# A change to a kernel

A Trainium2 kernel in raw Bass. Each change is traced through the code before it is run; then its result is given, and at the end why.

## The inputs

From the reference program:

~~~python
D_MODEL = 1024
BATCH = 1
SEQ = 128
DEPTH = 1
DEC_BATCH = 1
DEC_SEQ = 1024
PAST_LEN = 128
GRID_W = 64
ML_HEADS = 4
ML_DK = 128
ML_DV = 128
ML_WIDTH = ML_HEADS * ML_DV
HG_HEADS = 4
HG_DK = 128
HG_DV = 128
HG_WIDTH = HG_HEADS * HG_DV
AT_HEADS = 8
AT_KV_HEADS = 2
AT_GROUP = AT_HEADS // AT_KV_HEADS
AT_HD = 64
AT_WIDTH = AT_HEADS * AT_HD
N_BRANCH = 3
BRANCH_W = ML_WIDTH
FFN_HIDDEN = -(-8 * D_MODEL // (3 * 256)) * 256
CHUNK = 64
Q_BLOCK = 128
ROPE_THETA = 10000.0
EPS = 1e-6
IN_SIZES = (ML_HEADS * ML_DK, ML_HEADS * ML_DK, ML_WIDTH, ML_WIDTH, 2 * 2 * ML_HEADS,
            HG_HEADS * HG_DK, 2 * HG_HEADS * HG_DK, HG_WIDTH, HG_WIDTH,
            AT_HEADS * AT_HD, AT_KV_HEADS * AT_HD, AT_KV_HEADS * AT_HD, N_BRANCH * D_MODEL)
IN_COLS = 2 * ML_HEADS * ML_DK + 2 * ML_WIDTH + 4 * ML_HEADS + 3 * HG_HEADS * HG_DK + 2 * HG_WIDTH + (AT_HEADS + 2 * AT_KV_HEADS) * AT_HD + N_BRANCH * D_MODEL
~~~

The reference program's inputs, by name, type and shape:

~~~text
x_prompt: float32 [1, 128, 1024]
x_sample: float32 [1, 1024, 1024]
c: float32 [1, 1024]
cache_k: float32 [1, 1, 128, 2, 64]
cache_v: float32 [1, 1, 128, 2, 64]
state_ml_C: float32 [1, 1, 2, 4, 128, 128]
state_ml_n: float32 [1, 1, 2, 4, 128]
state_ml_m: float32 [1, 1, 2, 4]
state_hg_S: float32 [1, 1, 2, 4, 128, 128]
c_ctx: float32 [1024]
w_ada: float32 [1, 1024, 6144]
b_ada: float32 [1, 6144]
norm1_g: float32 [1, 1024]
norm2_g: float32 [1, 1024]
w_in: float32 [1, 1024, 8464]
ml_gate_b: float32 [1, 2, 2, 4]
ml_norm_g: float32 [1, 512]
hg_lb_logits: float32 [1, 2, 512]
hg_norm_g: float32 [1, 512]
q_norm_g: float32 [1, 64]
k_norm_g: float32 [1, 64]
w_branch: float32 [1, 3, 512, 1024]
w_out: float32 [1, 1024, 1024]
w_ffn_in: float32 [1, 1024, 5632]
w_ffn_out: float32 [1, 2816, 1024]
final_g: float32 [1024]
~~~

## The kernel

This version passes the check below. Parts that the changes do not touch are left out, as marked.

~~~python
from contextlib import ExitStack
import concourse.bass as bass
import numpy as np
from concourse import mybir
F32 = mybir.dt.float32
F32R = mybir.dt.float32r
I32 = mybir.dt.int32
BF16 = mybir.dt.bfloat16
ALU = mybir.AluOpType
ACT = mybir.ActivationFunctionType
AX = mybir.AxisListType
P = 128
D = 1024
KD = D // P
CTX, LAT = 128, 1024
T = CTX + LAT
NT = T // P
# ... lines 18 to 34 left out
NFQ = len(FEAT)
# ... lines 36 to 41 left out
def three_passes(pe, out, lhs, rhs, first, last):
    for n, (a, b) in enumerate(HL):
# ... lines 44 to 89 left out
def columns(v, link, g, cols, n, done):
    b0 = 24 * n
    bias = g.vcol[:, b0:b0 + 16].unsqueeze(2).broadcast_to([P, 16, 2])
    link(v.tensor_tensor(g.mcol[:], cols.rearrange("p (t v) -> p t v", v=2), bias, ALU.add))
    link(v.tensor_scalar(g.mcol[:, 8:16, :], g.mcol[:, 8:16, :], 1.0, None, ALU.add))
    link(v.tensor_tensor(g.mod[:, 2 * n, :, :], g.mcol[:, 8:16, :],
                         g.vcol[:, 48 + 8 * n:56 + 8 * n].unsqueeze(2).broadcast_to([P, 8, 2]), ALU.mult))
    v.tensor_copy(g.mod[:, 2 * n + 1, :, :], g.mcol[:, 0:8, :]).then_inc(done, 1)
def front(nc, g):
# ... lines 99 to 104 left out
    with Phase(nc, "prj") as ph:
# ... lines 106 to 142 left out
        TB = NTB + 1
        NB = TB + NFQ
# ... lines 145 to 147 left out
        for b in range(NB):
# ... lines 149 to 166 left out
        def _(sp):
# ... lines 168 to 174 left out
            def weights(b):
                for s, u in enumerate(UW[b]):
# ... lines 177 to 198 left out
            for b in range(1, NB):
# ... lines 200 to 206 left out
                for a in BLOCKS.get(b, ()):
                    for s, u in enumerate(UA[a]):
# ... lines 209 to 232 left out
        def _(gp):
# ... lines 234 to 240 left out
            for n, (t0, nt) in enumerate(GROUPS):
                gp.wait_ge(squared, t0 + nt)
                gp.tensor_scalar(ms[:, t0:t0 + nt], ss[:, t0:t0 + nt], 1.0 / D, EPS, ALU.mult, ALU.add).then_inc(pool, 1)
# ... lines 244 to 251 left out
        def _(pe):
            def turn(n):
                gi_, k = n // KD, n % KD
                t0, nt = GROUPS[gi_]
                if k == 0:
                    pe.wait_ge(xs_done, t0 + nt)
                if n >= 4:
                    pe.wait_ge(h_full, n - 3)
                for i in range(nt):
                    mm = pe.transpose(ps[:, n % 4, i * P:(i + 1) * P], xt[:, t0 + i, k * P:(k + 1) * P], g.ident[:])
                mm.then_inc(turned, 1)
# ... lines 263 to 325 left out
            for n in range(16):
                turn(n)
# ... lines 328 to 330 left out
            for n in range(16, 20):
                turn(n)
            tile(0, 4)
            for n in range(20, 24):
                turn(n)
# ... lines 336 to 344 left out
            for b in range(3, TB):
                for i in range(NT):
                    tile(b, i)
                    for h, a in enumerate(BLOCKS.get(b, ())):
# ... lines 349 to 353 left out
            for b in range(TB, NB):
# ... lines 355 to 370 left out
        def _(act):
# ... lines 372 to 381 left out
            def hi(b):
# ... lines 383 to 385 left out
                for s, u in enumerate(UW[b]):
# ... lines 387 to 439 left out
            for b in range(TB, NB):
                f = b - TB
                if b + 1 < NB:
# ... lines 443 to 459 left out
        def _(v):
            link = Chain(v, dve)
            def lo(b):
                width = 4 * blk_width(b)
                for s, u in enumerate(UW[b]):
# ... lines 465 to 487 left out
            def rows_out(a):
# ... lines 489 to 491 left out
                v.tensor_tensor(grow[q:q + 2, :], ps[q:q + 2, 6, :], brow[q:q + 2, :], ALU.add).then_inc(sum_done, 1)
            def gates():
                for j in range(6):
                    ty, at = j % 2, slice(j // 2 * TH, j // 2 * TH + TH)
                    v.wait_ge(g_mm, j + 1)
                    v.tensor_scalar((gi, gf)[ty][:, at], ps[0:GR, 6 + ty, 0:TH], bias[:, ty:ty + 1], None, ALU.add).then_inc(g_taken, 1)
# ... lines 498 to 505 left out
                for d in range(2):
# ... lines 507 to 510 left out
                    link(v.tensor_tensor_scan(run(cum, 0, T), run(keep, 0, T), run(gf, 0, T), 0.0, ALU.mult, ALU.add))
                    link(v.tensor_tensor_scan(run(m, 0, CTX), run(gf, 0, CTX), run(gi, 0, CTX), 0.0, ALU.add, ALU.max))
                    link(v.tensor_tensor_scan(run(m, CTX, T), run(gf, CTX, T), run(gi, CTX, T), m0[at, :], ALU.add, ALU.max))
# ... lines 514 to 525 left out
                v.tensor_tensor(tiles(ws), tiles(u), wide(mp), ALU.add).then_inc(row_ws, 1)
                v.wait_ge(row_a, 1)
                v.tensor_tensor(tiles(wk), tiles(a), wide(ue), ALU.add).then_inc(row_wk, 1)
                link(v.tensor_copy(ctx_m[0:HEADS, :], m[0:HEADS, CTX - 1:CTX]))
                link(v.tensor_copy(ctx_m[32:GR, :], m[32:GR, 0:1]))
                v.tensor_tensor(dec[:], mp[:], ue[:], ALU.add).then_inc(ends, 1)
                v.tensor_scalar(nm[:], m, -1.0, None, ALU.mult).then_inc(row_m, 1)
            v.wait_ge(ident_done, 1)
            v.tensor_reduce(g.sel[:], g.ident[:].rearrange("p (j c) -> p c j", c=32)[:, 0:2, :], AX.X, ALU.add).then_inc(sel_done, 1)
# ... lines 535 to 564 left out
            for b in range(3, NB):
# ... lines 566 to 570 left out
                if b + 1 < NB:
# ... lines 572 to 600 left out
        self.at = {"PE": 0, "ACT": 0, "DVE": 0, "SP": 0}
# ... lines 602 to 604 left out
        self.at[who] = min(lo + n, most)
# ... lines 606 to 609 left out
        for j in self._next("SP", n, self.tiles):
# ... lines 611 to 670 left out
def mlstm(nc, g):
    io, ps = g.io, g.ps
    V1 = DK + 1
    SC, TR, CA, CB, YT, CT = range(6)
    OUT = (4, 0, 4)
    with Phase(nc, "mls") as ph:
# ... lines 677 to 703 left out
        def _(sp):
            gate = lambda h, lo, hi: g.gate_dram[h, lo:hi, :].rearrange("r t -> (r t)")
            def early(h):
# ... lines 707 to 711 left out
                for dst, src in ((ub[s][:].rearrange("p d t -> p (d t)"), gate(h, 0, 2).partition_broadcast(P)),
# ... lines 713 to 722 left out
            def late(h):
                if h:
                    sp.wait_ge(sem["omm"], 6 * h)
                sp.dma_start(wsb[:].rearrange("p d t -> p (d t)"), gate(h, 2, 4).partition_broadcast(P)).then_inc(sem["wsl"], 16)
# ... lines 727 to 731 left out
            with nc.allow_non_contiguous_dma(reason="one norm weight for a partition"):
# ... lines 733 to 765 left out
        def _(pe):
# ... lines 767 to 791 left out
            def out(h, n):
# ... lines 793 to 795 left out
                for d in range(2):
                    for j in range(3):
                        t = 3 * n + j
                        c = slice(t * P, t * P + P)
                        to = ps[:, OUT[n] + d, j * V1:j * V1 + V1]
                        mm = pe.matmul(to, ub[s][:, d, c], va[s][:, t, :], start=True, stop=t == 0)
                        if t:
                            mm = pe.matmul(to, wsb[:, d, c], st[:, d, t, :], start=False, stop=True)
# ... lines 804 to 908 left out
        def _(v):
            link = Chain(v, sem["dve"])
            QS = DK ** -0.5
            def work(h):
# ... lines 913 to 933 left out
                for n in groups:
                    for d in range(2):
# ... lines 936 to 942 left out
                        for j in order:
                            t = first + j
                            add = ps[:, (CA, CB)[m % 2], j * V1:j * V1 + V1]
                            nxt = t + 1 if d == 0 else t - 1
                            if t == 0:
                                ins = v.tensor_copy(st[:, d, 0, :], add)
                            elif 1 <= nxt < NT:
                                ins = v.scalar_tensor_tensor(out=st[:, d, nxt, :], in0=st[:, d, t, :],
                                                             scalar=decb[s][:, NT * d + t:NT * d + t + 1], in1=add,
                                                             op0=ALU.mult, op1=ALU.add)
# ... lines 953 to 960 left out
                for n in groups:
# ... lines 962 to 970 left out
                    for j in range(3):
                        ins = v.scalar_tensor_tensor(out=y[:, 3 * n + j, :], in0=o[1][:, j, 0:DK], scalar=den[:, 1, j:j + 1],
                                                     in1=y[:, 3 * n + j, :], op0=ALU.mult, op1=ALU.add)
# ... lines 974 to 977 left out
                    v.tensor_reduce(ss[:, three], sq[:], AX.X, ALU.add).then_inc(sem["ss"], 1)
# ... lines 979 to 988 left out
def hgrn(nc, g):
    io, ps = g.io, g.ps
    LEVELS = 8
    OUT = (4, 5, 6)
    with Phase(nc, "hgr") as ph:
# ... lines 994 to 1014 left out
        def taken(l, d):
# ... lines 1016 to 1019 left out
        def _(sp):
# ... lines 1021 to 1037 left out
            with nc.allow_non_contiguous_dma(reason="one norm weight for a partition"):
# ... lines 1039 to 1052 left out
        def _(gp):
            gp.memset(half[:], -0.5).then_inc(sem["const"], 1)
            gp.memset(ad[:], 0.0).then_inc(sem["const"], 1)
            for h in range(HEADS):
                gp.wait_ge(sem["pc"], 12 * h + 12)
                for b in range(4):
                    r = slice(32 * b, 32 * b + 32)
                    gp.tensor_tensor(am[r, :, r], ad[r, 0, :, :], ad[r, 1, :, :], ALU.add).then_inc(sem["diag"], 1)
# ... lines 1061 to 1069 left out
        def _(pe):
            def level(h, l, dirs=(0, 1)):
                s = h % 2
                for d in dirs:
# ... lines 1074 to 1076 left out
                    if l >= 2:
                        pe.wait_ge(sem["upd"], 14 * h + 2 * (l - 2) + d + 1)
                        pe.wait_ge(sem["pc"], 12 * h + taken(l - 2, d))
# ... lines 1080 to 1094 left out
            def work(h):
# ... lines 1096 to 1128 left out
                def turn(m):
                    n, d = m // 2, m % 2
                    first = 3 * n if d == 0 else 6 - 3 * n
                    if m < 2:
                        pe.wait_ge(sem["upd"], 14 * h + 12 + d + 1)
                        pe.wait_ge(sem["far"], 4 * h + 2)
                    else:
                        pe.wait_ge(sem["kte"], 6 * h + m - 1)
                    for j in range(3):
                        c = slice((first + j) * P, (first + j) * P + P)
                        mm = pe.transpose(ps[:, m % 2, j * P:j * P + P], kp[:, d, c], g.ident[:])
                    mm.then_inc(sem["ktm"], 1)
# ... lines 1141 to 1153 left out
                turn(0)
                turn(1)
                for m in range(6):
                    state(m)
                    if m < 4:
                        turn(m + 2)
# ... lines 1160 to 1186 left out
        def _(act):
# ... lines 1188 to 1193 left out
            def work(h):
                s = h % 2
                fill.store(act, 5)
                for d in range(2):
                    act.wait_ge(sem["lmm"], 16 * h + 12 + d + 1)
                    kb, qb = far_order(d)
                    for half_ in range(2):
                        at, to = 64 * half_ + 32 * kb, 64 * half_ + 32 * qb
                        ins = act.activation(am[at:at + 32, :, to:to + 32],
# ... lines 1203 to 1205 left out
                for d in range(2):
                    act.wait_ge(sem["lmm"], 16 * h + 14 + d + 1)
                    kb, qb = far_order(d)
                    rows, to = slice(64 * kb, 64 * kb + 64), slice(64 * qb, 64 * qb + 64)
                    act.activation(am[rows, 0:5, to], ps[rows, 2 + 2 * d, 0:320].rearrange("p (t c) -> p t c", c=64), ACT.Copy)
                    act.activation(am[rows, 5:NT, to], ps[rows, 3 + 2 * d, 0:256].rearrange("p (t c) -> p t c", c=64),
# ... lines 1212 to 1250 left out
        def _(v):
# ... lines 1252 to 1260 left out
            def work(h):
# ... lines 1262 to 1291 left out
                for n in range(3):
                    for d in range(2):
# ... lines 1294 to 1299 left out
                        for j in range(3) if d == 0 else (2, 1, 0):
                            t = first + j
                            add = ps[:, 2 + m % 2, j * P:j * P + P]
# ... lines 1303 to 1306 left out
                            if t == 0:
                                ins = v.tensor_copy(st[:, d, 0, :], add)
                            elif 1 <= nxt < NT:
                                ins = v.scalar_tensor_tensor(out=st[:, d, nxt, :], in0=st[:, d, t, :],
                                                             scalar=tot[7][:, d, t:t + 1], in1=add,
                                                             op0=ALU.mult, op1=ALU.add)
# ... lines 1313 to 1318 left out
                for n in range(3):
# ... lines 1320 to 1323 left out
                    v.tensor_reduce(ss[:, three], sq, AX.X, ALU.add).then_inc(sem["ss"], 1)
# ... lines 1325 to 1345 left out
def attention(nc, g):
# ... lines 1347 to 1353 left out
    with Phase(nc, "att") as ph:
# ... lines 1355 to 1385 left out
        names = ("load qload const knd kpow kout ktm kte qd qpow rope cpart qtm qte csmm cmx cex cptm cpte comm cdone "
                 "part s1 mx nm ptm pte s2 ex pv on yout kv dve mly mlw mlhi b0y1 b0y2 b0w b0yh b0wh b0yl b0wl b0mm b0ev b0out0 b0out1 b0out2 b1lo")
# ... lines 1388 to 1432 left out
        def _(gp):
# ... lines 1434 to 1441 left out
            def rope(n):
# ... lines 1443 to 1448 left out
                for e in range(2):
# ... lines 1450 to 1453 left out
                    gp.tensor_tensor(o[:, :, :, e], u1[:], u2[:], ALU.subtract if e == 0 else ALU.add).then_inc(sem["rope"], 1)
# ... lines 1455 to 1467 left out
        def _(pe):
# ... lines 1469 to 1493 left out
            for part in range(2):
                rows = (P, H1)[part]
                for kv in range(KV):
                    for t0, nt in ((0, 4), (4, 4), (8, 2)):
                        if n >= 6:
                            pe.wait_ge(sem["kte"], n - 5)
                        for t in range(nt):
                            mm = pe.transpose(ps[0:rows, n % 6, t * P:t * P + P],
                                              kpart[part][:, t0 + t, kv, :].bitcast(F32), g.ident[:])
# ... lines 1503 to 1552 left out
                    pe.wait_ge(sem["on"], n + 1)
# ... lines 1554 to 1559 left out
                pe.wait_ge(sem["on"], 2 * i + 1)
# ... lines 1561 to 1565 left out
            def group(i, kv, more):
# ... lines 1567 to 1569 left out
                if more:
                    if kv == 0:
                        pe.wait_ge(sem["part"], 2 * i + 2)
                    else:
                        pe.wait_ge(sem["part"], 2 * i + 3)
# ... lines 1575 to 1592 left out
            pe.wait_ge(sem["part"], 1)
# ... lines 1594 to 1609 left out
        def _(act):
# ... lines 1611 to 1636 left out
            for n in range(12):
                act.wait_ge(sem["ktm"], n + 1)
                part, kv, (t0, nt) = n // 6, n // 3 % 2, ((0, 4), (4, 4), (8, 2))[n % 3]
                rows = (P, H1)[part]
                act.activation(kt[part][0:rows, kv, t0 * P:(t0 + nt) * P], ps[0:rows, n % 6, 0:nt * P], ACT.Copy).then_inc(sem["kte"], 1)
# ... lines 1642 to 1708 left out
        def _(v):
# ... lines 1710 to 1725 left out
            v.tensor_reduce(kss[:], flat(k2[:]), AX.X, ALU.add).then_inc(sem["knd"], 1)
            v.wait_ge(sem["knd"], 2)
            v.tensor_scalar(kms[:], kss[:], 1.0 / HD, EPS, ALU.mult, ALU.add).then_inc(sem["knd"], 1)
            gq = grow[:, 0, :].rearrange("p (d e) -> p d e", e=2)
            for c, (e, t) in enumerate(((0, 0), (1, 1), (0, 1), (1, 0))):
# ... lines 1731 to 1740 left out
            for e in range(2):
                link(v.tensor_tensor(r1[:], x[:, :, :, :, 0], w(e), ALU.mult))
                link(v.tensor_tensor(r2[:], x[:, :, :, :, 1], w(1 - e), ALU.mult))
                link(v.tensor_tensor(o[:, :, :, :, e], r1[:], r2[:], ALU.subtract if e == 0 else ALU.add))
# ... lines 1745 to 1754 left out
            def norm_a(n):
# ... lines 1756 to 1758 left out
                v.tensor_reduce(qss[:], q2[:], AX.X, ALU.add).then_inc(sem["qd"], 1)
                v.wait_ge(sem["qd"], 4 * n + 2)
                v.tensor_scalar(qms[:], qss[:], 1.0 / HD, EPS, ALU.mult, ALU.add).then_inc(sem["qd"], 1)
# ... lines 1762 to 1766 left out
            def split(kv, done):
                x = qr[:].rearrange("p (a k) d -> p k a d", k=KV)[:, kv]
                link(v.tensor_copy(qpart[kv][:, :, 1:H1], x))
                v.tensor_tensor(qpart[kv][:, :, H1:H2], x, qpart[kv][:, :, 1:H1].bitcast(F32), ALU.subtract).then_inc(done, 1)
# ... lines 1771 to 1785 left out
            split(0, sem["part"])
            split(1, sem["part"])
# ... lines 1788 to 1797 left out
            v.sem_inc(sem["on"], 1)
# ... lines 1799 to 1807 left out
                                ALU.mult).then_inc(sem["on"], 1)
            def ahead(kv):
                if kv == 0:
                    return
                for k in range(4):
                    v.wait_ge(sem["mlhi"], k + 1)
                    v.tensor_tensor(g.ys0[:, 4 + k, :], g.ys0[:, 4 + k, :].bitcast(F32), g.ys0[:, k, :].bitcast(F32),
                                    ALU.subtract).then_inc(sem["b1lo"], 1)
                for b in range(2):
                    v.wait_ge(sem["mlhi"], 5 + b)
                    v.tensor_tensor(g.wt[:, 2 + b, :], g.wraw[:, 2048 * b:2048 * b + 2048], g.wt[:, b, :].bitcast(F32),
                                    ALU.subtract).then_inc(sem["b1lo"], 1)
            def tile(i, more, more2):
                for kv in range(KV):
                    if more:
                        if kv == 0:
                            v.wait_ge(sem["rope"], 6 * i + 12)
                            v.wait_ge(sem["ptm"], use(i, 0))
                        else:
                            v.wait_ge(sem["ptm"], use(i, 3))
                        split(kv, sem["part"])
                    else:
                        ahead(kv)
                    if kv == 0 or more:
                        for a in range(G):
                            shift(2 * i + kv + 1, 1 - kv, a)
                            if kv and more2 and a == 1:
                                norm_a(i + 3)
                            if kv and more2 and a == 2:
                                norm_b(i + 3, qtab[:, bass.ds(i + 2, 1)].rearrange("p a c d -> p (a c) d"))
                    normed(2 * i + kv, kv)
            for a in range(G):
                shift(0, 0, a)
            with v.Fori(0, 6) as i:
                link.loop(i, 4)
                tile(i, True, True)
            link.end(6)
            tile(6, True, False)
            tile(7, False, False)
def branch_tile(pe, ps, t, ws, y, banks=None, thirds=range(3)):
    ws = [x.rearrange("p (k n) -> p k n", k=4) for x in ws]
    banks = banks or [3 * (t % 2) + c for c in range(3)]
    for c in thirds:
        for k in range(4):
            mm = three_passes(pe, ps[:, banks[c], 0:TH], [x[:, k, t % 4 * P:t % 4 * P + P] for x in ws],
                              [y[:, 4 * b + k, c * TH:(c + 1) * TH] for b in range(2)], k == 0, k == 3)
    return mm
def blend(nc, g):
    io, ps = g.io, g.ps
    KB, NB = 4, 3
    with Phase(nc, "mrg") as ph:
        wide = g.zb[:, 0:8 * T].rearrange("p (k t) -> p k t", t=T)
        ys = [None, g.ys0[:], wide]
        spare = g.ys0[:].rearrange("p k t -> p (k t)")
        raw = [g.wraw[:, 2048 * s:2048 * s + 2048] for s in range(2)]
        quarter = [g.wraw[:, D * i:D * i + D] for i in range(4)]
        w = [[g.wt[:, 2 * n + s, :] for s in range(2)] for n in range(2)]
        wo = [[spare[:, 2 * D * k + D * n:2 * D * k + D * n + D] for n in range(2)] for k in range(4)]
        wo += [[g.wt[:, 2 * n + (k - 4) // 2, k % 2 * D:k % 2 * D + D] for n in range(2)] for k in range(4, KD)]
        bg = [g.xf[:, i, :] for i in range(4)]
        part = [g.xf[:, 4 + i, :] for i in range(2)]
        done = [g.xf[:, 6 + i, :] for i in range(2)]
        g1 = g.zf[:, 8 * T:8 * T + 2 * D].rearrange("p (a n) -> p a n", a=2)
        h = [wide, g.xb]
        g.h = h
        free = g.merged[:].rearrange("p k t -> p (k t)")
        xin, x1, xs, hm = ([free[:, (2 * n + i) * D:(2 * n + i + 1) * D] for i in range(2)] for n in range(4))
        hm = [x.rearrange("p (k n) -> p k n", k=KD) for x in hm]
        junk = free[:, 8 * D:9 * D]
        ss, ms, rstd = (ph.sb(n, [P, NT]) for n in ("ss", "ms", "rstd"))
        half = ph.sb("half", [P, 1])
        y_in = [ph.sem(f"y_in{k}") for k in range(KB)]
        w_in = [ph.sem(f"w_in{i}") for i in range(2)]
        done_in = [ph.sem(f"done_in{i}") for i in range(2)]
        bg_in = [ph.sem(f"bg_in{i}") for i in range(4)]
        wo_in = [ph.sem(f"wo_in{i}") for i in range(4)]
        x_in = [ph.sem(f"x_in{i}") for i in range(2)]
        x_out = [ph.sem(f"x_out{i}") for i in range(2)]
        y_hi, y_lo, w_hi, w_lo, wo_hi, wo_lo = (ph.sem(n) for n in ("y_hi", "y_lo", "w_hi", "w_lo", "wo_hi", "wo_lo"))
        mm_done, taken, bg_sig, summed, m_hi, m_lo = (ph.sem(n) for n in ("mm_done", "taken", "bg_sig", "summed", "m_hi", "m_lo"))
        dve, g_in, o_mm, gated, x1_done, squared = (ph.sem(n) for n in ("dve", "g_in", "o_mm", "gated", "x1_done", "squared"))
        pool, rstd_done, xs_done, turned = (ph.sem(n) for n in ("pool", "rstd_done", "xs_done", "turned"))
# ... lines 1890 to 1901 stand in the diff
                sp.dma_start(ys[2][:, KB + k, :].bitcast(F32), g.y_dram[r:r + P, :]).then_inc(y_in[k], 16)
            def weight(s):
                sp.dma_start(raw[s], io["w_branch"][3 + s]).then_inc(w_in[s], 16)
            for i in range(3):
                stored(i)
            branch(0)
# ... lines 1908 to 1925 stand in the diff
            sp.wait_ge(wo_lo, KD)
            for s in range(2):
                sp.dma_start(raw[s], io["w_ffn_in"][s]).then_inc(ahead, 16)
            for i in range(2, NT):
                sp.wait_ge(x1_done, i - 1)
                sp.dma_start(xin[i % 2], io["x_sample"][i * P - P:i * P, :]).then_inc(x_in[i % 2], 16)
            sp.wait_ge(ahead, 32)
        @block.gpsimd
        def _(gp):
            gp.memset(half[:], -0.5).then_inc(pool, 1)
# ... lines 1936 to 1942 stand in the diff
                gp.tensor_scalar(ms[:, i:i + 1], ss[:, i:i + 1], 1.0 / D, EPS, ALU.mult, ALU.add).then_inc(pool, 1)
                gp.wait_ge(pool, i + 2)
                gp.tensor_tensor(rstd[:, i:i + 1], ms[:, i:i + 1], half[:], ALU.pow).then_inc(rstd_done, 1)
        @block.scalar
        def _(act):
            def branch_hi(n, k):
                act.wait_ge(y_in[k], 16)
                act.activation(ys[n][:, k, :], ys[n][:, KB + k, :].bitcast(F32), ACT.Copy).then_inc(y_hi, 1)
            def weight_hi(n, s):
                act.wait_ge(w_in[s], 16)
                act.wait_ge(mm_done, 4 + 4 * s)
                act.activation(w[0][s], raw[s], ACT.Copy).then_inc(w_hi, 1)
            def out_hi(k):
                act.wait_ge(wo_in[k % 4], 16 * (k // 4) + 16)
                act.wait_ge(mm_done, 8 if k < 4 else 12 if k < 6 else 16)
                act.activation(wo[k][0], quarter[k % 4], ACT.Copy).then_inc(wo_hi, 1)
            def merged_hi(k):
                act.wait_ge(summed, k + 1)
                act.wait_ge(mm_done, 16)
                act.activation(h[0][:, k, :], g.merged[:, k, :], ACT.Copy).then_inc(m_hi, 1)
            def gate(m):
                act.wait_ge(bg_in[m % 4], 16 * (m // 4) + 16)
# ... lines 1965 to 1975 stand in the diff
                        if t >= 6:
                            weight_hi(n + 1, t - 6)
                    else:
                        if t < 4:
                            out_hi(t)
                        if t in (5, 6):
                            out_hi(t - 1)
            merged_hi(0)
            merged_hi(1)
            out_hi(6)
            merged_hi(2)
            out_hi(7)
            for k in range(3, KD):
                merged_hi(k)
            def square(i):
                act.wait_ge(x1_done, i + 1)
                act.dma_start(g.x1_dram[i * P:i * P + P, :], x1[i % 2]).then_inc(x_out[i % 2], 16)
                if i:
                    act.wait_ge(squared, i)
                act.activation(junk, x1[i % 2], ACT.Square, accum_out=ss[:, i:i + 1]).then_inc(squared, 1)
                act.wait_ge(rstd_done, i + 1)
                if i >= 2:
                    act.wait_ge(turned, i - 1)
                act.activation(xs[i % 2], x1[i % 2], ACT.Copy, scale=rstd[:, i:i + 1]).then_inc(xs_done, 1)
            def split(i):
                act.wait_ge(h_full, i + 1)
                act.activation(h[0][:, :, i * P:i * P + P], hm[i % 2][:], ACT.Copy).then_inc(h_hi, 1)
            for i in range(NT):
                square(i)
                if i:
                    split(i - 1)
            act.wait_ge(ahead, 32)
            act.wait_ge(o_mm, NT)
            act.activation(g.wt[:, 0, :], raw[0], ACT.Copy).then_inc(next_hi, 1)
            split(NT - 1)
            act.wait_ge(x_out[0], 16 * 5)
            act.wait_ge(x_out[1], 16 * 4)
        @block.vector
        def _(v):
            link = Chain(v, dve)
            def branch_lo(n, k):
                x = ys[n]
                v.wait_ge(y_hi, k + 1)
                v.tensor_tensor(x[:, KB + k, :], x[:, KB + k, :].bitcast(F32), x[:, k, :].bitcast(F32), ALU.subtract).then_inc(y_lo, 1)
            def weight_lo(n, s):
                v.wait_ge(w_hi, s + 1)
                v.tensor_tensor(w[1][s], raw[s], w[0][s].bitcast(F32), ALU.subtract).then_inc(w_lo, 1)
            def out_lo(k):
                v.wait_ge(wo_hi, k + 1)
                v.tensor_tensor(wo[k][1], quarter[k % 4], wo[k][0].bitcast(F32), ALU.subtract).then_inc(wo_lo, 1)
            def merged_lo(k):
                v.wait_ge(m_hi, k + 1)
                if k == 4:
                    v.wait_ge(summed, KD)
                v.tensor_tensor(h[1][:, k, :], g.merged[:, k, :], h[0][:, k, :].bitcast(F32), ALU.subtract).then_inc(m_lo, 1)
            for n in (1, 2):
# ... lines 2032 to 2046 stand in the diff
                    else:
                        v.tensor_tensor(to, ps[:, 3 * (t % 2):3 * (t % 2) + 3, 0:TH], by, ALU.mult).then_inc(taken, 1)
# ... lines 2049 to 2055 stand in the diff
                    if n < 2:
                        if 2 <= t < 6:
                            branch_lo(n + 1, t - 2)
                        if t == 6:
                            weight_lo(n + 1, 0)
                    else:
                        if t < 4:
                            out_lo(t)
                        if t in (5, 6):
                            out_lo(t - 1)
            merged_lo(1)
            out_lo(6)
            merged_lo(2)
            out_lo(7)
            for k in range(3, KD):
                merged_lo(k)
            v.wait_ge(g_in, 32)
            v.wait_ge(m_lo, KD)
            def residual(i):
                who = min(i, 1)
                v.wait_ge(o_mm, i + 1)
                if i >= 2:
                    v.wait_ge(x_out[i % 2], 16 * (i // 2))
                    v.wait_ge(xs_done, i - 1)
                v.tensor_tensor(x1[i % 2].rearrange("p (a n) -> p a n", a=2), ps[:, 2 * (i % 2):2 * (i % 2) + 2, :],
                                g1[:, who, :].rearrange("p (a n) -> p a n", a=2), ALU.mult).then_inc(gated, 1)
                v.wait_ge(gated, i + 1)
                v.wait_ge(x_in[i % 2], 16 * (i // 2) + 16)
                v.tensor_tensor(x1[i % 2], x1[i % 2], xin[i % 2], ALU.add).then_inc(x1_done, 1)
            def modulated(i):
                who = min(i, 1)
                col = lambda c: g.mod[:, c, :, who:who + 1].broadcast_to([P, KD, P])
                if i >= 2:
                    v.wait_ge(h_lo, i - 1)
                v.wait_ge(turned, i + 1)
                v.tensor_tensor(hm[i % 2], ps[:, 4 + 2 * (i % 2):6 + 2 * (i % 2), :].rearrange("p a (k n) -> p (a k) n", n=P),
                                col(2), ALU.mult).then_inc(scaled, 1)
                v.wait_ge(scaled, i + 1)
                v.tensor_tensor(hm[i % 2], hm[i % 2], col(3), ALU.add).then_inc(h_full, 1)
            def split(i):
                v.wait_ge(h_hi, i + 1)
                v.tensor_tensor(h[1][:, :, i * P:i * P + P], hm[i % 2], h[0][:, :, i * P:i * P + P].bitcast(F32),
                                ALU.subtract).then_inc(h_lo, 1)
            for i in range(NT):
                residual(i)
                if i >= 1:
                    modulated(i - 1)
                if i >= 2:
                    split(i - 2)
            split(NT - 2)
            v.wait_ge(next_hi, 1)
            v.tensor_tensor(g.wt[:, 2, :], raw[0], g.wt[:, 0, :].bitcast(F32), ALU.subtract)
            modulated(NT - 1)
            split(NT - 1)
        @block.tensor
        def _(pe):
            for m in range(16):
                n, t, s = 1 + m // 8, m % 8, m % 8 // 4
                if n == 2 and t == 0:
                    pe.wait_ge(y_lo, KB)
                if n == 2 and t % 4 == 0:
                    pe.wait_ge(w_lo, s + 1)
                if m == 0:
                    pe.sem_inc(mm_done, 1)
# ... lines 2120 to 2130 stand in the diff
                if i >= 2:
                    pe.wait_ge(scaled, i - 1)
                for k in range(KD):
                    mm = pe.transpose(ps[:, 4 + 2 * (i % 2) + k // 4, k % 4 * P:k % 4 * P + P], xs[i % 2][:, k * P:k * P + P],
                                      g.ident[:])
                mm.then_inc(turned, 1)
            def out(i, k):
                for n in range(2):
                    mm = three_passes(pe, ps[:, 2 * (i % 2) + n, :], [x[:, k, i * P:i * P + P] for x in h],
# ... lines 2140 to 2146 stand in the diff
                out(0, k)
# ... lines 2148 to 2159 stand in the diff
    with Phase(nc, "ffn") as ph:
        raw, raw1 = g.wraw[:, 0:UNIT], g.wraw[:, UNIT:2 * UNIT]
        w = [[g.wt[:, 2 * n + i, :].rearrange("p (k n) -> p k n", k=KD) for i in range(2)] for n in range(2)]
        spare, spare_f = g.ys0[:].rearrange("p k t -> p (k t)"), g.yf[:].rearrange("p t d -> p (t d)")
        a = [[spare[:, (2 * n + i) * T:(2 * n + i + 1) * T] for i in range(2)] for n in range(2)]
        ow = [[spare[:, 4 * T + (2 * n + i) * D:4 * T + (2 * n + i + 1) * D] for i in range(2)] for n in range(2)]
        gate, oraw = g.zf[:, 8 * T:9 * T], g.zf[:, 9 * T:9 * T + D]
        g2 = [spare_f[:, 4 * T + 4 * D:8 * T], g.hole[:, 0:512]]
        pw = [g.wrawr[:, UNIT + n * D:UNIT + n * D + D] for n in range(2)]
        pw_last = [g.wt[:, 2 * n, 0:D] for n in range(2)]
        fg, g2p = g.wraw[:, 0:D], g.wraw[:, D:2 * D]
        xp, junk = g.wtf[:, 0, D:2 * D], g.wtf[:, 2, D:2 * D]
        ss, ms, rstd = (ph.sb(n, [P, NT]) for n in ("ss", "ms", "rstd"))
        half = ph.sb("half", [P, 1])
        pool, mean_done = ph.sem("pool"), ph.sem("mean_done")
        w_in, o_in = ph.sem("w_in"), ph.sem("o_in")
        w_hi, w_lo, p_hi, p_lo, o_gated, o_hi, o_lo = (ph.sem(n) for n in ("w_hi", "w_lo", "p_hi", "p_lo", "o_gated", "o_hi", "o_lo"))
        gu_mm, silu, prod, a_hi, a_lo = (ph.sem(n) for n in ("gu_mm", "silu", "prod", "a_hi", "a_lo"))
        out_mm, added, cleared, x1_in, g2_in, last_in = (ph.sem(n) for n in ("out_mm", "added", "cleared", "x1_in", "g2_in", "last_in"))
        prompt, squared, rstd_done, y_done, y_out = (ph.sem(n) for n in ("prompt", "squared", "rstd_done", "y_done", "y_out"))
        GATE, UP, OUT = 0, 3, 6
        L, LS = NH - 1, 1
        LATE = (0, 3, 1, 4)
        block = ph.block()
        @block.sync
        def _(sp):
            def load(j):
                sp.wait_ge(w_lo, j)
                sp.dma_start(raw, io["w_ffn_in"][bass.ds(j, 1)].rearrange("a p n -> (a p) n")).then_inc(w_in, 16)
            def load_out(j):
                sp.wait_ge(o_lo, j)
                sp.dma_start(oraw, io["w_ffn_out"][bass.ds(j * P, P), :]).then_inc(o_in, 16)
            sp.sem_inc(w_in, 32)
            sp.dma_start(oraw, io["w_ffn_out"][0:P, :]).then_inc(o_in, 16)
            for n in range(2):
                sp.dma_start(g2[n], g.gate_rows[1, D + 512 * n:D + 512 * n + 512].partition_broadcast(P)).then_inc(g2_in, 16)
            for i in range(0, LAT // P, 4):
                sp.dma_start(g.acc[:, 1 + i:5 + i, :],
                             g.x1_dram[P + i * P:P + (i + 4) * P, :].rearrange("(t p) d -> p t d", p=P)).then_inc(x1_in, 16)
            with sp.Fori(0, NH - 2) as i:
                load(i + 2)
                load_out(i + 1)
            sp.wait_ge(o_lo, L)
            sp.dma_start(oraw, io["w_ffn_out"][L * P:L * P + P, :]).then_inc(o_in, 16)
            sp.wait_ge(w_lo, NH)
            sp.dma_start(g2p, g.gate_rows[0, D:2 * D].partition_broadcast(P)).then_inc(last_in, 16)
            sp.dma_start(fg, io["final_g"].partition_broadcast(P)).then_inc(last_in, 16)
            sp.wait_ge(gu_mm, 6 * L)
            sp.dma_start(xp, g.x1_dram[0:P, :]).then_inc(last_in, 16)
            for i in range(NT):
                sp.wait_ge(y_done, i + 1)
                dst = g.outs["y_sample"][i * P - P:i * P, :] if i else g.outs["y_prompt"]
                sp.dma_start(dst, g.acc[:, i, :]).then_inc(y_out, 16)
            sp.wait_ge(y_out, 16 * NT)
        @block.gpsimd
        def _(gp):
            gp.memset(g.acc[:, 0, :], 0.0).then_inc(cleared, 1)
            gp.memset(half[:], -0.5).then_inc(pool, 1)
            gp.wait_ge(pool, 1)
            for i in range(NT):
                gp.wait_ge(mean_done, i + 1)
                gp.tensor_tensor(rstd[:, i:i + 1], ms[:, i:i + 1], half[:], ALU.pow).then_inc(rstd_done, 1)
        @block.scalar
        def _(act):
            act.sem_inc(silu, 3)
            def w_split(j, s, first=False):
                act.wait_ge(w_in, 16 * j + 16)
                if not first:
                    act.wait_ge(gu_mm, 6 * j - 6)
                act.activation(w[0][s].rearrange("p k n -> p (k n)"), raw1 if first else raw, ACT.Copy).then_inc(w_hi, 1)
            def gated(j, t, n, first=False):
                act.wait_ge(gu_mm, 6 * j + n + 1)
                if not first:
                    act.wait_ge(a_lo, 3 * j + t - 2)
                act.activation(gate[:, t * TH:t * TH + TH], ps[:, GATE + t, 0:TH], ACT.Silu).then_inc(silu, 1)
            def a_split(j, s, t):
                act.wait_ge(prod, 3 * j + t + 4)
                act.activation(a[0][s][:, t * TH:t * TH + TH], gate[:, t * TH:t * TH + TH], ACT.Copy).then_inc(a_hi, 1)
            def prompt_hi(j, s, into, first=False):
                act.wait_ge(o_in, 16 * j + 16)
# ... lines 2240 to 2243 left out
                act.activation(into, oraw, ACT.Copy).then_inc(p_hi, 1)
# ... lines 2245 to 2286 left out
        def _(v):
# ... lines 2288 to 2293 left out
            def add(n, u, bank):
                dst = g.acc[:, u // 2, u % 2 * 512:u % 2 * 512 + 512]
                v.wait_ge(out_mm, n + u + 1)
                v.tensor_tensor(dst, dst, ps[:, bank, :], ALU.add).then_inc(added, 1)
            def adds(j, us):
                for u in us:
                    add(18 * j, u, OUT + u % 2)
# ... lines 2301 to 2309 left out
            def times_up(j, t, n):
# ... lines 2311 to 2313 left out
                v.tensor_tensor(gate[:, r], gate[:, r], ps[:, UP + t, 0:TH], ALU.mult).then_inc(prod, 1)
            def a_split(j, s, t):
                r = slice(t * TH, t * TH + TH)
                v.wait_ge(a_hi, 3 * j + t + 1)
                v.tensor_tensor(a[1][s][:, r], gate[:, r], a[0][s][:, r].bitcast(F32), ALU.subtract).then_inc(a_lo, 1)
# ... lines 2319 to 2344 left out
            def last_add(u):
                add(18 * (L - 1), u, OUT + u % 2 if u < 9 else LATE[(u - 9) % 4])
            def residual():
# ... lines 2348 to 2351 left out
                v.tensor_tensor(g.acc[:, 0, :], g.acc[:, 0, :], xp, ALU.add).then_inc(prompt, 2)
# ... lines 2353 to 2503 left out
        with nc.sbuf_tensor("xf", [P, KD, T], F32) as g.xf:
# ... lines 2505 to 2516 left out
def lay_out(i):
    w_in = np.asarray(i["w_in"])[0]
    o = {}
    at = {}
    pos = 0
    for name, n in (("mq", 512), ("mk", 512), ("mv", 512), ("mo", 512), ("mg", 16), ("hq", 512), ("hf", 1024),
                    ("hi", 512), ("hg", 512), ("aq", 512), ("ak", 128), ("av", 128), ("bg", 3072)):
        at[name] = w_in[:, pos:pos + n]
# ... lines 2525 to 2528 left out
    last = np.concatenate([at["ak"], at["av"], at["mg"]], axis=1)
# ... lines 2530 to 2534 left out
    o["w_fill"] = np.concatenate([units(feat, P)[list(FILLED)], units(at["bg"], P), units(wb[0], HALF)[0:2]])
# ... lines 2536 to 2596 left out
~~~

## The check

Each version is built for the chip and then run in the instruction-level simulator with its race detector on. The run must end, and the outputs must be finite and agree with the reference within bounds. A version can fail by a data race, a semaphore race, a deadlock, NaN or inf, wrong values, a read of memory that it has not written, or a refusal by the build. The simulator fills memory that was never written with NaN and refuses most reads of bytes that still belong to an earlier tile.

## Change 1, to the kernel above

~~~diff
--- before.py
+++ after.py
@@ -1890,12 +1890,15 @@
         scaled, h_full, h_hi, h_lo = (ph.sem(n) for n in ("scaled", "h_full", "h_hi", "h_lo"))
         ahead, next_hi = ph.sem("ahead"), ph.sem("next_hi")
         APART = (6, 7, 2)
+        GATES = [(n, t) for t in range(4) for n in range(2)] + [(1, t) for t in range(4, 8)]
+        GATES += [(2, t) for t in range(4)] + [(n, t) for t in range(4, 8) for n in (0, 2)]
+        place = {x: i for i, x in enumerate(GATES)}
         block = ph.block()
         @block.sync
         def _(sp):
             def stored(i):
                 if i >= 2:
-                    sp.wait_ge(taken, 2 * i - 3)
+                    sp.wait_ge(taken, place[0, i - 2] + 1)
                 sp.dma_start(done[i % 2], g.b0_dram[i * P:i * P + P, :]).then_inc(done_in[i % 2], 16)
             def branch(k):
                 r = (2 * KB + k) * P
@@ -1908,18 +1911,18 @@
             stored(3)
             branch(1)
             branch(2)
-            stored(4)
             branch(3)
             weight(0)
+            weight(1)
+            stored(4)
             stored(5)
-            weight(1)
-            stored(6)
             for who in range(2):
                 sp.dma_start(g1[:, who, :], g.gate_rows[who, 0:D].partition_broadcast(P)).then_inc(g_in, 16)
-            stored(7)
             for k in range(KD):
                 sp.wait_ge(w_lo if k < 4 else wo_lo, 1 + k // 2 if k < 4 else k - 3)
                 sp.dma_start(quarter[k % 4], io["w_out"][k * P:k * P + P, :]).then_inc(wo_in[k % 4], 16)
+            stored(6)
+            stored(7)
             sp.wait_ge(m_lo, KD)
             sp.dma_start(xin[0], io["x_prompt"]).then_inc(x_in[0], 16)
             sp.dma_start(xin[1], io["x_sample"][0:P, :]).then_inc(x_in[1], 16)
@@ -1936,7 +1939,7 @@
             for n in range(8 * NB):
                 if n >= 4:
                     gp.wait_ge(taken, n - 3)
-                r = (n if n >= 16 else n // 2 + 8 * (n % 2)) * P
+                r = (8 * GATES[n][0] + GATES[n][1]) * P
                 gp.dma_start(bg[n % 4], g.bg_dram[r:r + P, :]).then_inc(bg_in[n % 4], 16)
             for i in range(NT):
                 gp.wait_ge(squared, i + 1)
@@ -1965,11 +1968,9 @@
                 act.activation(bg[m % 4], bg[m % 4], ACT.Sigmoid).then_inc(bg_sig, 1)
             for n in (1, 2):
                 for t in range(8):
-                    if n == 1:
-                        gate(2 * t)
-                        gate(2 * t + 1)
-                    else:
-                        gate(16 + t)
+                    if t < 4 if n == 1 else t >= 4:
+                        gate(place[0, t])
+                    gate(place[n, t])
                     if n < 2:
                         if 2 <= t < 6:
                             branch_hi(n + 1, t - 2)
@@ -2032,15 +2033,20 @@
                 for t in range(8):
                     if n == 2 and t == 0:
                         weight_lo(2, 1)
-                    m = 2 * t + 1 if n == 1 else 16 + t
+                    m = place[n, t]
                     into = g.merged[:, t, :]
-                    if n == 1:
+                    if t < 4 if n == 1 else t >= 4:
+                        at = place[0, t]
                         v.wait_ge(done_in[t % 2], 16 * (t // 2) + 16)
-                        v.wait_ge(bg_sig, m)
-                        v.tensor_tensor(into, done[t % 2], bg[(m - 1) % 4], ALU.mult).then_inc(taken, 1)
+                        v.wait_ge(bg_sig, at + 1)
+                        to = into if n == 1 else done[t % 2]
+                        v.tensor_tensor(to, done[t % 2], bg[at % 4], ALU.mult).then_inc(taken, 1)
+                        if n == 2:
+                            v.wait_ge(taken, at + 1)
+                            link(v.tensor_tensor(into, into, to, ALU.add))
                     v.wait_ge(mm_done, 8 * (n - 1) + t + 1)
                     v.wait_ge(bg_sig, m + 1)
-                    to, by = (x.rearrange("p (a n) -> p a n", a=3) for x in (part[t % 2], bg[m % 4]))
+                    to, by = (x.rearrange("p (a n) -> p a n", a=3) for x in (into if n == 1 and t >= 4 else part[t % 2], bg[m % 4]))
                     if n == 1 and t == 2:
                         v.tensor_tensor(to[:, 0:2], ps[:, APART[0]:APART[0] + 2, 0:TH], by[:, 0:2], ALU.mult)
                         v.tensor_tensor(to[:, 2], ps[:, APART[2], 0:TH], by[:, 2], ALU.mult).then_inc(taken, 1)
@@ -2049,7 +2055,7 @@
                     if n == 2 and t == 7:
                         merged_lo(0)
                     v.wait_ge(taken, m + 1)
-                    if n == 1:
+                    if n == 1 and t < 4:
                         link(v.tensor_tensor(into, into, part[t % 2], ALU.add))
                     if n == 2:
                         v.tensor_tensor(into, into, part[t % 2], ALU.add).then_inc(summed, 1)
@@ -2120,11 +2126,11 @@
                     continue
                 if m == 2:
                     branch_tile(pe, ps, t, [x[s] for x in w], ys[n], APART, range(2))
-                    pe.wait_ge(taken, 2)
+                    pe.wait_ge(taken, place[1, 0] + 1)
                     branch_tile(pe, ps, t, [x[s] for x in w], ys[n], APART, range(2, 3)).then_inc(mm_done, 1)
                     continue
                 if m > 2:
-                    pe.wait_ge(taken, 2 * m - 2 if m < 10 else m + 7)
+                    pe.wait_ge(taken, place[1 + (m - 2) // 8, (m - 2) % 8] + 1)
                 branch_tile(pe, ps, t, [x[s] for x in w], ys[n]).then_inc(mm_done, 1)
             def turn(i):
                 pe.wait_ge(xs_done, i + 1)
@@ -2140,7 +2146,7 @@
                                       [x[:, 512 * n:512 * n + 512] for x in wo[k]], k == 0, k == KD - 1)
                 if k == KD - 1:
                     mm.then_inc(o_mm, 1)
-            pe.wait_ge(taken, 8 * NB - 1)
+            pe.wait_ge(taken, place[2, 6] + 1)
             for k in range(KD):
                 pe.wait_ge(m_lo, k + 1)
                 pe.wait_ge(wo_lo, k + 1)
@@ -2148,12 +2154,12 @@
                 if k == 0:
                     pe.wait_ge(taken, 8 * NB)
                 out(1, k)
-            turn(0)
             for i in range(2, NT):
                 pe.wait_ge(gated, i - 1)
                 for k in range(KD):
                     out(i, k)
-                turn(i - 1)
+                turn(i - 2)
+            turn(NT - 2)
             turn(NT - 1)
 def ffn(nc, g):
     io, ps = g.io, g.ps
~~~

### Trace

1. Hunks in order.
 - Setup: adds `GATES` and `place`, 24 entries.
 - SP `stored`: new `taken` threshold for refilling `done[i % 2]`.
 - SP order: `weight(1)` moves up, and `stored(6)`, `stored(7)` move below the `quarter` loads.
 - Pool: the row of `g.bg_dram` loaded into `bg[n % 4]`.
 - ACT: the order of `gate`.
 - DVE: branch 0 of tiles 4 to 7 moves into pass n=2. It is multiplied in place in `done[t % 2]`, then added to `merged`. Pass n=1 of those tiles writes `merged` directly.
 - PE: `taken` thresholds in the branch products and before `out(0, k)`, and `turn` runs one step later.

2. Numbers of `place`: (0,t)=2t and (1,t)=2t+1 for t<4; (1,4..7)=8..11; (2,0..3)=12..15; (0,4..7)=16,18,20,22; (2,4..7)=17,19,21,23. DVE increments `taken` once per product. Pass n=1 gives 1..8 for tiles 0 to 3 and 9..12 for tiles 4 to 7. Pass n=2 gives 13..16, then 17/18, 19/20, 21/22, 23/24. So `taken` equals place+1 after each product.

3. Do Pool and ACT follow that order? Pool loads `r = (8 * GATES[n][0] + GATES[n][1]) * P` into slot n%4 after `taken` n-3, meaning product n-4 has completed. The old formula gave branch n%2, tile n//2 for n<16, which is the same row layout. ACT calls `gate` 0,1,…,7, then 8..11, 12..15, then 16,17,…,23: `gate(place[0, t])` comes before `gate(place[n, t])` where both run. DVE waits `bg_sig` at+1 or m+1. These agree.

4. Do the branch products on PE keep their banks? At m=3, place[1,1]+1=4, the old value 2*3-2. At m=8, place[1,6]+1=11. At m=10, place[2,0]+1=13. At m=15, place[2,5]+1=20. Each is the product that emptied the same three banks two tiles earlier. Tile m=2 uses bank 2 for its last third and waits `taken` 2, the reading of banks 0 to 2 by tile 0. Before `out(0, k)` the threshold is 22, (2,6), which used banks 0 to 2; `out(0)` writes 0 and 1. `out(1)` writes 2 and 3 after 24. Bank hand-over holds.

5. Direct write of `merged` in pass n=1, t>=4: `into` has T=1152 columns, 3 x 384, so the `a=3` view fits the product. The operands are one PSUM input and `bg` in SBUF, like before. In pass n=2 the first read of those bytes is `link(v.tensor_tensor(into, into, to, ALU.add))`, long after `v.wait_ge(taken, m + 1)` at the end of the pass n=1 tile. They are written before they are read.

6. SP refills of `done`. For i=2..5 the thresholds are 1, 3, 5, 7. In pass n=1 the product reads `done[t % 2]` and writes `into`, and nothing reads `done` afterwards, so `taken` does mean the slot is free. For i=6 the threshold is place[0,4]+1=17, and for i=7 it is 19. Does 17 still mean that `done[0]` is free?

7. DVE at n=2, t=4: `to = into if n == 1 else done[t % 2]` gives `to` = `done[0]`. The product `v.tensor_tensor(to, done[t % 2], bg[at % 4], ALU.mult).then_inc(taken, 1)` takes `taken` from 16 to 17 and leaves its result in `done[0]`. Next come `v.wait_ge(taken, at + 1)`, that is 17, and `link(v.tensor_tensor(into, into, to, ALU.add))`. That add reads all of `done[0]` after `taken` is already 17. SP's `sp.wait_ge(taken, place[0, i - 2] + 1)` for i=6 passes at the same 17, and its DMA then writes `done[0]`.

8. Could an earlier instruction on SP hold `stored(6)` back past that add? Ahead of it is the `quarter` loop, whose last wait is `wo_lo` >= 4 for k=7. The fourth `wo_lo` comes from `out_lo(3)` on DVE at n=2, t=3, before tile 4 begins. SP has therefore no condition that lies after the add. The add's own signal is on the chain semaphore `dve`, which `stored` does not wait for. Pool and PE are not between them either. Nothing orders the add's read and the DMA's write.

9. Size of the window: the add covers 1152 fp32 columns; the Trainium skill on VectorE gives an fp32 `tensor_tensor` as (N+151)/0.96 ns, about 1.36 µs. The DMA skill page gives about 0.6 µs to first byte on the sync path, so the write may well land inside the read. Ordering is missing whatever the timing. The same holds at t=5: `taken` 19 releases `stored(7)` into `done[1]` while the add for tile 5 reads it. Tiles 6 and 7 have no refill behind them.

10. Is there a deadlock that would come sooner? SP: `stored(4)` waits 5 and `stored(5)` waits 7, both reached in pass n=1 at t=2 and t=3, whose `done` tiles 0 to 3 are already issued. Both `weight` loads precede those. The `quarter` loads need `w_lo` 1 and 2, the second from `weight_lo(2, 1)` at the start of pass n=2, then `wo_lo` 1..4 by t=3. DVE tile 6 needs `stored(6)`, which needs 17 from tile 4. No cycle appears.

11. `turn` one step later: PE for i=2 waits `gated` 1, runs `out(2)`, then `turn(0)`. DVE `modulated(0)` follows `residual(1)` and waits `turned` 1, which needs `gated` 1 and `xs_done` 1 only. ACT `square(2)` waits `turned` 1, available. Middle trip i=5: `gated` 4 comes from `residual(3)`, after `modulated(1)`, `turned` 2 from i=3. Last trip i=8: `gated` 7 comes from `residual(6)`, after `modulated(4)` and `turned` 5 from i=6; then `turn(6)` needs `xs_done` 7 and `scaled` 5. `turn(7)` and `turn(8)` follow. Every wait is fed.

12. Weighing: the numbering, banks and wait chains close. The one fault is the early release of `done[0]` and, later, `done[1]`: the product's `taken` lets SP overwrite a slot that the following add still reads. It exists on every schedule as an unordered pair and is met first at tile 4 of pass n=2. Wrong values could follow from it, but the race detector should stop on the unordered pair first. The forecast is a data race.

Verdict before the run: it fails with a data race (chance of passing: 4 in 100).

### Result

The version failed with a data race.

~~~text
RaceCondition: Single-core race (core 0)
READ(xf) without proper synchronization with prior op WRITE(xf) that updates mrg_done_in0 to 64, but this READ only waited on mrg_done_in0 >= 48 since its last clear or decrement (30 increments before that are not counted). The prior op is SDMA packets on HWDGE queue of SP (qSPDynamicHW) engines 0,1,2,3,4,5,6,7,8,9,10,11,12,13,14,15 (#237 on engine 0).
Prior Instruction I-13227 :  SP DMACopy wait:S[mrg_taken]>=17 out=[dt.float32@xf_set+6912:[[9216, 128], [1, 1152]]] in=[dt.float32@b0_dram_set+884736:[[1152, 128], [1, 1152]]] queue=qSPDynamicHW mode=Copy oob_is_err=True cce_op=AluOpType.bypass single_packet=False ant_dge_precooked=True  update:S[mrg_done_in0]+=16
Current Instruction I-13628 : DVE TensorTensor wait:S[mrg_taken]>=17 out=[dt.float32@merged_set+4608:[[9216, 128], [1, 1152]]] in=[dt.float32@merged_set+4608:[[9216, 128], [1, 1152]], dt.float32@xf_set+6912:[[9216, 128], [1, 1152]]] op=AluOpType.add  update:S[mrg_dve]++1
~~~

## Trying a fix

Steps 6 to 9 found this: I-13628 is tile 4's add, reading `done[0]` at xf+6912; I-13227 is `stored(6)`, released by the same `mrg_taken` 17 and raising `mrg_done_in0` to 64. The product must leave `done`; `part[t % 2]` is free then, so tile 5 is mended too.

~~~diff
--- before.py
+++ after.py
@@ -2040,5 +2040,5 @@
                         v.wait_ge(done_in[t % 2], 16 * (t // 2) + 16)
                         v.wait_ge(bg_sig, at + 1)
-                        to = into if n == 1 else done[t % 2]
+                        to = into if n == 1 else part[t % 2]
                         v.tensor_tensor(to, done[t % 2], bg[at % 4], ALU.mult).then_inc(taken, 1)
                         if n == 2:
~~~

With the product in `part[t % 2]`, nothing reads `done` after it, so `taken` 17 and 19 truly free both slots. All counts stay. The new risk is reuse of `part`: its previous reader is tile t-2's add on the same engine, with later waited products between, and the linked add precedes the branch 2 product that overwrites it. Banks, gates and the shifted `turn` recount cleanly. What remains is a hidden second fault or the left-out body of `Chain`. Chance of passing: 90 in 100.

The patched version passed the check.

The run confirms that the patch passes the check; it was not run on a chip. It cures the fault: `done[t % 2]` is now read last by the product that raises `taken`. "The product must leave `done`" is too strong, since a refill signal raised after the add would serve as well. No hunk is given up and no wait added, and the one line covers tiles 4 and 5. The risk named for `Chain` was a guess at left-out lines.

## Why change 1 failed

The rule comes from the code: where an engine's instruction reads a slot last and a DMA refills it, and no other wait or drain of the DMA's issuer lies after that read, the slot may be released only by a signal that is ordered after that read. Before the change the branch 0 product wrote straight into `merged`, so the instruction that raised `taken` was also the last to read `done`, and the same semaphore could release the refill.

A chip could be harmed as well. By the Trainium skill's DMA page the only semaphore wait is the issuing sequencer's before dispatch, so the DMA may replace the product with tile 6's raw values. The damage itself was not run.

The trace in hindsight. Steps 6 to 8 decided it, and they hold: the refill's threshold is reached while the add has still to read the slot, and no SP wait lies after that add. Recounted: 17 and 19 from `place`, `wo_lo` 4 from `out_lo(3)`, and (1152+151)/0.96 ≈ 1357 ns. The message confirms the `dve` signal of the add, which step 8 took although `Chain` is left out. It also names the DMA write as the prior operation and the read as the current one; that order, like the overlap of step 9, can spoil the add. The failure itself does not settle the `turn` and bank checks; the patched version keeps those hunks and passed the check as a whole, in the simulator.

To carry over. When a change adds a read of a slot after the one that used to be its last, check that the signal which lets a DMA refill the slot is raised by that later read or by something ordered after it.
